# A change to a kernel

A Trainium2 kernel in Tile. Each change is traced through the code before it is run; then its result is given, and at the end why.

## The inputs

From the reference program:

~~~python
D_MODEL = 1024
BATCH = 1
SEQ = 1024
DEPTH = 1
CHUNK = 64
D_MIX = 2 * D_MODEL
SSD_WIDTH = D_MIX // 2
SSD_HEAD_DIM = 64
SSD_HEADS = SSD_WIDTH // SSD_HEAD_DIM
SSD_GROUPS = 2
SSD_HPG = SSD_HEADS // SSD_GROUPS
SSD_STATE = 128
SSD_CONV = 4
SSD_CONV_CH = SSD_WIDTH + 2 * SSD_GROUPS * SSD_STATE
SC_WIDTH = D_MIX - SSD_WIDTH
SC_GROUP_DIM = 64
SC_GROUPS = SC_WIDTH // SC_GROUP_DIM
SC_CONV = 3
IN_COLS = SSD_WIDTH + SSD_CONV_CH + SSD_HEADS + 3 * SC_WIDTH
N_EXPERT_GROUPS = 4
EXPERTS_PER_GROUP = 8
N_EXPERTS = N_EXPERT_GROUPS * EXPERTS_PER_GROUP
TOP_K_IN_GROUP = 2
D_FF_EXPERT = D_MODEL // 2
EXPERT_BLOCK = 128
EPS = 1e-6
kernel_name = "hymba_ssd_shortconv_hiermoe_layer"
_drawn_inputs = setup_inputs
def setup_inputs(seed: int = 0) -> dict:
    key = jax.random.key(seed)
    ks = jax.random.split(key, 24)
    f32 = jnp.float32
    def nrm(k, shape, scale):
        return jax.random.normal(k, shape, f32) * scale
    x = nrm(ks[0], (BATCH, SEQ, D_MODEL), 1.0)
    norm_mix = 1.0 + nrm(ks[1], (DEPTH, D_MODEL), 0.02)
    w_in = nrm(ks[2], (DEPTH, D_MODEL, IN_COLS), D_MODEL ** -0.5)
    ssd_conv_w = nrm(ks[3], (DEPTH, SSD_CONV, SSD_CONV_CH), SSD_CONV ** -0.5)
    ssd_conv_b = nrm(ks[4], (DEPTH, SSD_CONV_CH), 0.01)
    dt0 = jnp.exp(jax.random.uniform(ks[5], (DEPTH, SSD_HEADS), f32,
                                     minval=math.log(1e-3), maxval=math.log(1e-1)))
    dt_bias = dt0 + jnp.log(-jnp.expm1(-dt0))
    a_log = jnp.log(jax.random.uniform(ks[6], (DEPTH, SSD_HEADS), f32, minval=1.0, maxval=16.0))
    d_skip = 1.0 + nrm(ks[7], (DEPTH, SSD_HEADS), 0.1)
    ssd_norm = 1.0 + nrm(ks[8], (DEPTH, SSD_WIDTH), 0.02)
    sc_conv_w = nrm(ks[9], (DEPTH, SC_CONV, SC_WIDTH), SC_CONV ** -0.5)
    sc_norm = 1.0 + nrm(ks[10], (DEPTH, SC_WIDTH), 0.02)
    w_out = nrm(ks[11], (DEPTH, D_MIX, D_MODEL), D_MIX ** -0.5)
    norm_ffn = 1.0 + nrm(ks[12], (DEPTH, D_MODEL), 0.02)
    w_router_group = nrm(ks[13], (DEPTH, D_MODEL, N_EXPERT_GROUPS), D_MODEL ** -0.5)
    w_router_expert = nrm(ks[14], (DEPTH, N_EXPERT_GROUPS, D_MODEL, EXPERTS_PER_GROUP), D_MODEL ** -0.5)
    w_gate = nrm(ks[15], (DEPTH, N_EXPERTS, D_MODEL, D_FF_EXPERT), D_MODEL ** -0.5)
    w_up = nrm(ks[16], (DEPTH, N_EXPERTS, D_MODEL, D_FF_EXPERT), D_MODEL ** -0.5)
    w_down = nrm(ks[17], (DEPTH, N_EXPERTS, D_FF_EXPERT, D_MODEL), D_FF_EXPERT ** -0.5)
    final_norm = 1.0 + nrm(ks[18], (D_MODEL,), 0.02)
    return {"x": x, "norm_mix": norm_mix, "w_in": w_in, "ssd_conv_w": ssd_conv_w,
            "ssd_conv_b": ssd_conv_b, "dt_bias": dt_bias, "a_log": a_log, "d_skip": d_skip,
            "ssd_norm": ssd_norm, "sc_conv_w": sc_conv_w, "sc_norm": sc_norm, "w_out": w_out,
            "norm_ffn": norm_ffn, "w_router_group": w_router_group,
            "w_router_expert": w_router_expert, "w_gate": w_gate, "w_up": w_up,
            "w_down": w_down, "final_norm": final_norm}
def setup_inputs(seed=0):
    import zlib
    import numpy as np
    out = dict(_drawn_inputs(seed))
    spreads = {}
    factors = {'ssd_conv_b': 4.485,
     'ssd_norm': 2.924,
     'sc_norm': 2.709,
     'norm_ffn': 2.813,
     'final_norm': 2.902}
    for name, (base, spread) in spreads.items():
        noise = np.random.default_rng([zlib.crc32(name.encode()), seed]).standard_normal(out[name].shape)
        drawn = base * np.exp(spread * noise) if base else spread * noise
        out[name] = __import__('jax').numpy.asarray(drawn.astype(out[name].dtype))
    for name, factor in factors.items():
        out[name] = (out[name] * factor).astype(out[name].dtype)
    return out
~~~

## The kernel

This version passes the check below.

~~~python
from contextlib import ExitStack
import concourse.bass as bass
import concourse.tile as tile
from concourse import mybir
from concourse._compat import with_exitstack
F32 = mybir.dt.float32
FR = mybir.dt.float32r
BF = mybir.dt.bfloat16
I32 = mybir.dt.int32
AF = mybir.ActivationFunctionType
OP = mybir.AluOpType
AX = mybir.AxisListType
P = 128
T = 1024
D = 1024
TB = 512
NT = 4
KD = D // P
H = 16
HP = 64
NE = 32
NG = 4
EG = 8
FF = 512
CAP = 96
NX = T * 2 // CAP
EPS = 1e-6
BIG = 1e30
FAR = float(1 << 20)
@with_exitstack
def layer(ctx: ExitStack, tc: tile.TileContext, x, norm_mix, w_in, ssd_conv_w, ssd_conv_b, dt_bias,
          a_log, d_skip, ssd_norm, sc_conv_w, sc_norm, w_out, norm_ffn, w_router_group,
          w_router_expert, w_gate, w_up, w_down, final_norm, out):
    nc = tc.nc
    x, out = x[0], out[0]
    w_in, w_out = w_in[0], w_out[0]
    w_gate, w_up, w_down = w_gate[0], w_up[0], w_down[0]
    cst = ctx.enter_context(tc.tile_pool(name="cst", bufs=1))
    rg = ctx.enter_context(tc.tile_pool(name="rg", bufs=1))
    tk = ctx.enter_context(tc.tile_pool(name="tk", bufs=4))
    ps = ctx.enter_context(tc.tile_pool(name="ps", bufs=1, space=bass.MemoryType.PSUM))
    dr = ctx.enter_context(tc.tile_pool(name="dr", bufs=1, space=bass.MemoryType.DRAM))
    ctx.enter_context(tc.manual_schedule())
    def C(shape, name, dt=F32):
        return cst.tile(shape, dt, name=name)
    def region(tag, shape, dt=F32):
        return rg.tile(shape, dt, name=tag, tag=tag)
    def temp():
        return tk.tile([P, 512], F32, name="tk")
    def junk():
        return tk.tile([P, D], BF, name="junk", tag="tk")
    def acc_bank():
        return ps.tile([P, 512], F32, name="acc", bufs=4)
    def sd_bank():
        return ps.tile([P, 512], F32, name="sd", bufs=3)
    def sm_bank():
        return ps.tile([P, 512], F32, name="sm")
    def row_bcast(ap, n, parts=P):
        return bass.AP(tensor=ap.tensor, offset=ap.offset, ap=[[0, parts], [1, n]])
    act, dve, pe, pool, sp = nc.scalar, nc.vector, nc.tensor, nc.gpsimd, nc.sync
    def copy_a(o, i, scale=1.0):
        act.activation(o, i, AF.Copy, scale=scale)
    def stt(o, a, s, b, op0, op1):
        dve.scalar_tensor_tensor(o, a, s, b, op0=op0, op1=op1)
    def tt(o, a, b, op):
        dve.tensor_tensor(o, a, b, op=op)
    def inv_root(o, i, n):
        act.activation(o, i, AF.Sqrt, bias=eps[:o.shape[0]], scale=1.0 / n)
        dve.reciprocal(o, o)
    acT_d = dr.tile([2 * 64, P], F32, name="acT_d")
    rb_d = dr.tile([2 * 16, TB], F32, name="rb_d")
    hg_d = dr.tile([T, D], F32, name="hg_d")
    acc_d = dr.tile([T, D], F32, name="acc_d")
    X = {}
    def load_x(h, tag):
        t = region(tag, [P, NT, D])
        for i in range(NT):
            sp.dma_start(t[:, i], x[h * TB + i * P:h * TB + (i + 1) * P, :])
        return t
    X[0] = load_x(0, "SC")
    prow = temp()
    prow = prow[:, :P]
    for o, n, src in ((0, 8, norm_mix), (8, 48, ssd_conv_w), (56, 12, ssd_conv_b), (68, 8, ssd_norm),
                      (76, 24, sc_conv_w), (100, 8, sc_norm), (108, 8, norm_ffn)):
        act.dma_start(prow[o:o + n, :], bass.AP(tensor=src.tensor, offset=src.offset, ap=[[P, n], [1, P]]))
    WR = region("WR", [P, 2, 2048])
    W = [region(f"W{i}", [P, 2, 1024], FR) for i in range(4)]
    blocks, loads = [], []
    def add_blocks(kind, h, js, w, c0, r0):
        for j in js:
            if kind == "dt" or j % 2 == 0:
                loads.append((w[r0:r0 + D, c0 + j * P:c0 + j * P + (P if kind == "dt" else 2 * P)], KD))
            blocks.append((kind, h, j, len(loads) - 1, 0 if kind == "dt" else j % 2))
    for h in range(2):
        add_blocks("dt", h, [0], w_in, 2560, 0)
        add_blocks("xbc", h, range(12), w_in, 1024, 0)
        for p in range(4):
            for kind, c0 in (("c", 3600), ("v", 4624), ("b", 2576)):
                add_blocks(kind, h, (2 * p, 2 * p + 1), w_in, c0, 0)
        for j in range(8):
            if j % 2 == 0:
                loads.append((w_in[j % 4 * 256:j % 4 * 256 + 512, j // 4 * 512:j // 4 * 512 + 512], 4))
            blocks.append(("z", h, j, len(loads) - 1, j % 2))
        for j0 in (0, 4):
            add_blocks("s", h, range(j0, j0 + 4), w_out, 0, 1024)
            add_blocks("d", h, range(j0, j0 + 4), w_out, 0, 0)
    NB = len(blocks)
    HB = NB // 2
    def load_w(s):
        if s < len(loads):
            src, k = loads[s]
            n = k * src.shape[1]
            sp.dma_start(WR[:, s % 2, 0:n].rearrange("p (k c) -> p k c", k=k), src.rearrange("(k p) c -> p k c", p=P))
    def raw_w(b):
        kind, _, _, s, c = blocks[b]
        if kind == "z":
            return WR[:, s % 2, c * 1024:(c + 1) * 1024]
        if kind == "dt":
            return WR[:, s % 2, 0:1024].rearrange("p (k c) -> p k c", k=KD)[:, :, 0:H]
        return WR[:, s % 2].rearrange("p (k c) -> p k c", k=KD)[:, :, c * P:(c + 1) * P]
    def split_w(b, copy=copy_a):
        if b < NB:
            kind = blocks[b][0]
            o = [W[b % 4][:, i] for i in range(2)]
            if kind == "dt":
                v = o[0].rearrange("p (k c) -> p k c", k=KD)
                o = [v[:, :, 0:H], v[:, :, H:2 * H]]
            elif kind != "z":
                o = [t.rearrange("p (k c) -> p k c", k=KD) for t in o]
            copy(o[0], raw_w(b))
            tt(o[1], raw_w(b), o[0].bitcast(F32), OP.subtract)
    load_w(0)
    load_w(1)
    dtb = C([P, H], "dtb")
    av = C([P, H], "av")
    dsk = C([P, H], "dsk")
    act.dma_start(dtb, row_bcast(dt_bias, H))
    act.dma_start(av, row_bcast(a_log, H))
    act.dma_start(dsk, row_bcast(d_skip, H))
    jp = tk.tile([P, P], I32, name="jp", tag="tk")
    pool.iota(jp, pattern=[[1, P]], base=0, channel_multiplier=-1)
    ident = C([P, P], "ident")
    dve.tensor_scalar(ident, jp, 0.0, None, op0=OP.is_equal)
    upper = C([P, P], "upper")
    dve.tensor_scalar(upper, jp, 0.0, None, op0=OP.is_ge)
    strict = C([P, P], "strict", BF)
    dve.tensor_scalar(strict, jp, 0.0, None, op0=OP.is_gt)
    ones = C([P, P], "ones")
    pool.memset(ones, 1.0)
    sel = temp()[:, 0:P]
    pool.memset(sel, 0.0)
    pool.memset(sel[0:64, 0:P:18], 1.0)
    pool.memset(sel[64:P, 1:P:18], 1.0)
    selw = C([P, P], "selw", FR)
    dve.tensor_copy(selw, sel)
    eps = C([P, 1], "eps")
    pool.memset(eps, EPS)
    hist = C([P, 12, 3], "hist")
    schist = C([P, 8, 2], "schist")
    S = C([P, D], "S")
    dtt = C([P, 64], "dtt")
    adt = C([P, 64], "adt")
    ac = C([P, 64], "ac")
    eac = C([P, 64], "eac")
    dec = C([P, 64], "dec")
    wdt = C([P, 64], "wdt")
    ssx = C([P, 8], "ssx")
    rsx = C([P, 8], "rsx")
    ssz = C([P, 8], "ssz")
    rsz = C([P, 8], "rsz")
    ssh = C([P, NT, 8], "ssh")
    rsh = C([P, 8], "rsh")
    wr2 = C([P, KD, 72], "wr2", FR)
    g2 = C([P, D], "g2")
    lg = C([P, NT, 36], "lg")
    pc = C([P, 116], "pc")
    def PC(i):
        return pc[:, i:i + 1]
    def prep_stats(h, i):
        act.activation(junk(), X[h][:, i], AF.Square, accum_out=ssx[:, h * 4 + i:h * 4 + i + 1])
    def prep_root(h, a, b):
        s = slice(h * 4 + a, h * 4 + b)
        inv_root(rsx[:, s], ssx[:, s], D)
    def prep_scale(h, i):
        dve.tensor_scalar(X[h][:, i], X[h][:, i], rsx[:, h * 4 + i:h * 4 + i + 1], None, op0=OP.mult)
    def halves(o, k, pt, scale):
        copy_a(o[:, 0, k], pt, scale=scale)
        stt(o[:, 1, k], pt, scale, o[:, 0, k].bitcast(F32), OP.mult, OP.subtract)
    def transpose_in(src, k, o, scale):
        pt = sd_bank()
        for i in range(NT):
            pe.transpose(pt[:, i * P:(i + 1) * P], src[:, i, k * P:(k + 1) * P], ident)
        halves(o, k, pt, scale)
    XT, XB, Y, SC, SCT, SST = {}, {}, {}, {}, {}, {}
    TA_IN = ("TA", "TB")
    for i in range(NT):
        prep_stats(0, i)
        prep_root(0, i, i + 1)
        prep_scale(0, i)
        if i == 0:
            pt = sd_bank()
            pe.transpose(pt[:, 0:116], prow[0:116, :], ident[0:116, 0:116])
            dve.tensor_copy(pc, pt[:, 0:116])
    act.activation(av, av, AF.Exp)
    dve.tensor_scalar(av, av, -1.0, None, op0=OP.mult)
    XT[0] = region(TA_IN[0], [P, 2, KD, TB], FR)
    for k in range(KD):
        transpose_in(X[0], k, XT[0], PC(k))
        if k == 0:
            split_w(0)
            load_w(2)
        if k == 3:
            split_w(1)
        if k == 5:
            split_w(2)
    todo, U = {}, {}
    def at(n, f, *a):
        todo.setdefault(n, []).append((f, a))
    def mm_block(o, b, t, start, stop):
        w = W[b % 4].rearrange("p s (k c) -> p s k c", k=KD)
        for k in range(KD):
            pe.matmul(o, w[:, 0, k], t[:, 0, k], start=start and k == 0, stop=False)
            pe.matmul(o, w[:, 0, k], t[:, 1, k], start=False, stop=False)
            pe.matmul(o, w[:, 1, k], t[:, 0, k], start=False, stop=stop and k == KD - 1)
    def mm_dt(o, b, t, k):
        w = W[b % 4][:, 0].rearrange("p (k c) -> p k c", k=KD)[:, k, 0:2 * H]
        for s in range(2):
            pe.matmul(o[0:2 * H, :], w, t[:, s, k], start=k == 0 and s == 0, stop=k == KD - 1 and s == 1)
    def mm_z(o, b, t, u):
        w = W[b % 4].rearrange("p s (k c) -> p s k c", k=2)
        for i in range(NT):
            c = slice(i * P, (i + 1) * P)
            for q in range(2):
                k = 2 * u + q
                pe.matmul(o[i], t[:, 0, k, c], w[:, 0, q], start=k == 0, stop=False)
                pe.matmul(o[i], t[:, 0, k, c], w[:, 1, q], start=False, stop=False)
                pe.matmul(o[i], t[:, 1, k, c], w[:, 0, q], start=False, stop=k == KD - 1)
    def dt_post(h, j, pt):
        U["dt"] = temp()
        dve.tensor_copy(U["dt"][0:2 * H, :], pt[0:2 * H, :])
    def dt_turn(h):
        t = U.pop("dt")
        pt = sd_bank()
        for i in range(NT):
            pe.transpose(pt[:, i * 2 * H:(i + 1) * 2 * H], t[0:2 * H, i * P:(i + 1) * P], ident[0:2 * H, 0:2 * H])
        dt_soft(h, pt)
    def b64(t):
        return t[:, None, :].to_broadcast([P, NT, H])
    def v64(t):
        return t.rearrange("p (c h) -> p c h", c=NT)
    def dt_soft(h, pt):
        dts = temp()
        dt1, dt2, dt3 = (dts[:, i * 64:(i + 1) * 64] for i in range(3))
        pv = pt[:, :128].rearrange("p (c h) -> p c h", c=NT)
        tt(v64(dt1), pv[:, :, 0:H], b64(dtb), OP.add)
        tt(v64(dt1), v64(dt1), pv[:, :, H:2 * H], OP.add)
        stt(dt2, dt1, -1.0, dt1, OP.mult, OP.min)
        act.activation(dt2, dt2, AF.Exp)
        dve.tensor_scalar(dt3, dt2, 1.0, None, op0=OP.add)
        act.activation(dtt, dt3, AF.Ln)
        dve.tensor_scalar(dt3, dt3, -1.0, None, op0=OP.add)
        dve.tensor_scalar(adt, dt3, 0.0, None, op0=OP.is_equal)
        tt(dt3, dt3, adt, OP.add)
        dve.reciprocal(dt3, dt3)
        tt(dt3, dt3, dt2, OP.mult)
        tt(dtt, dtt, dt3, OP.mult)
        tt(adt, adt, dt2, OP.mult)
        tt(dtt, dtt, adt, OP.add)
        dve.tensor_scalar(dt1, dt1, 0.0, None, op0=OP.max)
        tt(dtt, dtt, dt1, OP.add)
        tt(v64(adt), v64(dtt), b64(av), OP.mult)
    CUM = {}
    def cum_mm(h):
        pt = CUM[h] = sd_bank()
        pe.matmul(pt[:, 0:64], upper, adt, start=True, stop=True)
        pe.matmul(pt[:, 64:128], ones, adt, start=True, stop=True)
        pe.matmul(pt[0:64, 128:256], adt, upper, start=True, stop=True)
    def cum_out(h):
        pt = CUM.pop(h)
        acT = temp()[0:64, 0:P]
        dve.tensor_copy(acT, pt[0:64, 128:256])
        pool.dma_start(acT_d[h * 64:(h + 1) * 64, :], acT)
        dve.tensor_copy(ac, pt[:, 0:64])
        tt(wdt, pt[:, 64:128], ac, OP.subtract)
        act.activation(eac, pt[:, 0:64], AF.Exp)
        act.activation(dec, pt[:, 64:128], AF.Exp)
        act.activation(wdt, wdt, AF.Exp)
        tt(wdt, wdt, dtt, OP.mult)
    def xbc_post(h, i, pt):
        o = XB[h][:, i]
        def w(q):
            return PC(8 + q * 12 + i)
        act.activation(o, pt, AF.Identity, bias=PC(56 + i), scale=w(3))
        for s in (1, 2, 3):
            stt(o[:, s:], pt[:, :TB - s], w(3 - s), o[:, s:], OP.mult, OP.add)
        if h == 0:
            dve.tensor_copy(hist[:, i], pt[:, TB - 3:])
        else:
            for s in (1, 2, 3):
                stt(o[:, :s], hist[:, i, 3 - s:], w(3 - s), o[:, :s], OP.mult, OP.add)
        LATE.append(o)
    LATE = []
    def xbc_silu():
        while LATE:
            o = LATE.pop()
            act.activation(o, o, AF.Silu)
    CSB = {}
    def c_post(h, j, pt):
        CSB[j] = temp()
        copy_a(CSB[j], pt)
    def v_post(h, j, pt):
        t = U["cv"][:, j % 2]
        if h == 1:
            dve.tensor_copy(t[:, 0:2], schist[:, j])
        tt(t[:, 2:], pt, CSB.pop(j), OP.mult)
        if h == 0:
            dve.tensor_copy(schist[:, j], t[:, TB:])
        copy_a(SC[h][:, j], t[:, 2:], scale=PC(92 + j))
        stt(SC[h][:, j], t[:, 1:TB + 1], PC(84 + j), SC[h][:, j], OP.mult, OP.add)
        stt(SC[h][:, j], t[:, 0:TB], PC(76 + j), SC[h][:, j], OP.mult, OP.add)
    SQ, SUM = {}, {}
    def parts(t):
        hi, lo = (tk.tile([P, 512], FR, name="part", tag="tk") for _ in range(2))
        copy_a(hi, t)
        tt(lo, t, hi.bitcast(F32), OP.subtract)
        return hi, lo
    def b_post(h, j, pt):
        tt(SC[h][:, j], SC[h][:, j], pt, OP.mult)
        act.activation(pt, SC[h][:, j], AF.Square)
        SQ[j] = parts(pt)
    def sc_sum(h, j):
        if j == 0:
            SUM[h] = sm_bank()
        for s, q in enumerate(SQ.pop(j)):
            pe.matmul(SUM[h][0:16, :], selw[:, j * 16:(j + 1) * 16], q, start=j == 0 and s == 0, stop=j == 7 and s == 1)
    RB = {}
    def sc_root(h):
        gs = temp()[0:16, :]
        inv_root(gs, SUM.pop(h)[0:16, :], 64)
        pool.dma_start(rb_d[h * 16:(h + 1) * 16, :], gs)
        RB[h] = region("P1", [P, KD, TB])
        for s in range(2):
            src = rb_d[h * 16 + s:h * 16 + s + 1, :]
            pool.dma_start(RB[h][s * 64:(s + 1) * 64],
                           bass.AP(tensor=src.tensor, offset=src.offset, ap=[[0, 64], [2 * TB, KD], [1, TB]]))
    def sc_norm_out(h, js):
        if js[0] == 0:
            SCT[h] = region(TA_IN[1 - h], [P, 2, KD, TB], FR)
        for j in js:
            o = SC[h][:, j]
            stt(o, o, PC(100 + j), RB[h][:, j], OP.mult, OP.mult)
            copy_a(SCT[h][:, 0, j], o)
        for j in js:
            tt(SCT[h][:, 1, j], SC[h][:, j], SCT[h][:, 0, j].bitcast(F32), OP.subtract)
    def ssd_seg_load(h, u):
        c, g = divmod(u, 2)
        src = acT_d[h * 64 + c * 16 + g * 8:h * 64 + c * 16 + g * 8 + 8, :]
        pool.dma_start(U["seg"][:, u % 3], row_bcast(src, 8 * P).rearrange("p (h l) -> p h l", h=8))
    def hd(t):
        return t.rearrange("p (h d) -> p h d", h=8)
    def per_head(t, c, g):
        a = t[:, c * H + g * 8:c * H + g * 8 + 8]
        return a[:, :, None].to_broadcast([P, 8, HP])
    def ssd_t(h, u):
        c, g = divmod(u, 2)
        cs = slice(c * P, (c + 1) * P)
        seg = U["seg"][:, u % 3]
        pt, pb = sd_bank(), sd_bank()
        for i in range(4):
            pe.transpose(pt[:, i * P:(i + 1) * P], XB[h][:, g * 4 + i, cs], ident)
        pe.transpose(pb[:, 0:P], XB[h][:, 8 + g, cs], ident)
        pe.matmul(pb[:, P:2 * P], XB[h][:, 8 + g, cs], XB[h][:, 10 + g, cs], start=True, stop=True)
        for r in range(8):
            k = c * H + g * 8 + r
            act.activation(seg[:, r], seg[:, r], AF.Relu, bias=ac[:, k:k + 1], scale=-1.0)
        act.activation(seg, seg, AF.Exp, scale=-1.0)
        U["t", u] = pt, pb
    def ssd_e(h, u):
        c, g = divmod(u, 2)
        pt, pb = U.pop(("t", u))
        w = U["xw"][:, u % 2]
        seg = U["seg"][:, u % 3]
        tt(U["CB"][:, u % 2], pb[:, P:2 * P], upper, OP.mult)
        copy_a(U["Bt"][:, u % 2], pb[:, 0:P])
        tt(seg, seg, U["CB"][:, u % 2][:, None, :].to_broadcast([P, 8, P]), OP.mult)
        tt(hd(w[:, 0]), hd(pt), per_head(dtt, c, g), OP.mult)
        tt(hd(w[:, 1]), hd(pt), per_head(wdt, c, g), OP.mult)
        tt(hd(w[:, 2]), hd(pt), dsk[:, g * 8:g * 8 + 8][:, :, None].to_broadcast([P, 8, HP]), OP.mult)
    def ssd_m(h, u):
        c, g = divmod(u, 2)
        w = U["xw"][:, u % 2]
        seg = U["seg"][:, u % 3]
        yd = sd_bank()
        for r in range(8):
            pe.matmul(yd[:, r * HP:(r + 1) * HP], seg[:, r], w[:, 0, r * HP:(r + 1) * HP], start=True, stop=True)
        yo = None
        if h or c:
            yo = sd_bank()
            pe.matmul(yo, XB[h][:, 10 + g, c * P:(c + 1) * P], S[:, g * 512:(g + 1) * 512], start=True, stop=True)
        st = None
        if not (h and c == NT - 1):
            st = sd_bank()
            pe.matmul(st, U["Bt"][:, u % 2], w[:, 1], start=True, stop=True)
        U["m", u] = yd, yo, st
    def ssd_post(h, u):
        c, g = divmod(u, 2)
        yd, yo, st = U.pop(("m", u))
        w = U["xw"][:, u % 2]
        gsl = slice(g * 512, (g + 1) * 512)
        y = Y[h][:, c, gsl]
        if yo is None:
            tt(y, yd, w[:, 2], OP.add)
            copy_a(S[:, gsl], st)
            return
        tt(hd(y), hd(yo), per_head(eac, c, g), OP.mult)
        tt(y, y, yd, OP.add)
        tt(y, y, w[:, 2], OP.add)
        if st is not None:
            tt(hd(S[:, gsl]), hd(S[:, gsl]), per_head(dec, c, g), OP.mult)
            tt(S[:, gsl], S[:, gsl], st, OP.add)
    def z_post(h, j, pt):
        if j % 4 == 3:
            for i in range(NT):
                zs = temp()
                act.activation(zs, pt[i], AF.Silu)
                y = Y[h][:, i, j // 4 * 512:(j // 4 + 1) * 512]
                tt(y, y, zs, OP.mult)
    def y_norm(h, g):
        s = slice(g * 4, g * 4 + 4)
        sq = junk()
        for i in range(NT):
            act.activation(sq[:, :512], Y[h][:, i, g * 512:(g + 1) * 512], AF.Square,
                           accum_out=ssz[:, g * 4 + i:g * 4 + i + 1])
        inv_root(rsz[:, s], ssz[:, s], 512)
        for i in range(NT):
            y = Y[h][:, i, g * 512:(g + 1) * 512]
            dve.tensor_scalar(y, y, rsz[:, g * 4 + i:g * 4 + i + 1], None, op0=OP.mult)
    def y_out(h, g):
        if g == 0:
            SST[h] = region(TA_IN[h], [P, 2, KD, TB], FR)
        for k in range(g * 4, g * 4 + 4):
            transpose_in(Y[h], k, SST[h], PC(68 + k))
    OUT, HT, LG, XR = {}, {}, {}, {}
    def o_room(h):
        U["ring"] = region("P2", [P, 8, 512])
    def ring(kind, j):
        o, n = ((0, 1), (1, 3), (4, 2), (6, 2))[kind]
        return U["ring"][:, o + j % n]
    def rows(t):
        return t.rearrange("p (i c) -> p i c", i=NT)
    def dram_cols(t, h, j):
        return t[h * TB:(h + 1) * TB, j * P:(j + 1) * P].rearrange("(i p) c -> p i c", p=P)
    def x_load(h, j):
        sp.dma_start(rows(ring(0, j)), dram_cols(x, h, j))
    def x_turn(h, j):
        pt = sd_bank()
        xr = ring(0, j)
        for i in range(NT):
            pe.transpose(pt[:, i * P:(i + 1) * P], xr[:, i * P:(i + 1) * P], ident)
        copy_a(ring(1, j), pt)
    def o_post(h, j, pt):
        tt(ring(1, j), ring(1, j), pt, OP.add)
        if not (h == 1 and j == KD - 1):
            HT[j] = parts(ring(1, j))
    def h_logits(h, j):
        if j == 0:
            LG[h] = sm_bank()
        if h == 1 and j == KD - 1:
            pe.matmul(LG[h][0:72, :], R["wr7"], ring(1, j), start=False, stop=True)
            return
        for s, q in enumerate(HT.pop(j)):
            pe.matmul(LG[h][0:72, :], wr2[:, j], q, start=j == 0 and s == 0, stop=h == 0 and j == KD - 1 and s == 1)
    def h_turn(h, j):
        pt = sd_bank()
        ht = ring(1, j)
        for i in range(NT):
            pe.transpose(pt[:, i * P:(i + 1) * P], ht[:, i * P:(i + 1) * P], ident)
        c = slice(j * P, (j + 1) * P)
        tt(rows(ring(2, j)), rows(pt), g2[:, None, c].to_broadcast([P, NT, P]), OP.mult)
        copy_a(ring(3, j), pt)
        sp.dma_start(dram_cols(hg_d, h, j), rows(ring(2, j)))
        sp.dma_start(dram_cols(acc_d, h, j), rows(ring(3, j)))
    def h_stats(h, j):
        sq = junk()
        for i in range(NT):
            act.activation(sq[:, :P], ring(3, j)[:, i * P:(i + 1) * P], AF.Square,
                           accum_out=ssh[:, i, j:j + 1])
    def h_root(h):
        s = slice(h * 4, h * 4 + 4)
        dve.tensor_reduce(rsh[:, s, None], ssh, axis=AX.X, op=OP.add)
        inv_root(rsh[:, s], rsh[:, s], D)
    def h_rows(h):
        U["lgT"] = temp()[0:72, :]
        copy_a(U["lgT"], LG.pop(h)[0:72, :])
    def h_cols(h):
        pt = sd_bank()
        for i in range(NT):
            pe.transpose(pt[:, i * 72:(i + 1) * 72], U["lgT"][:, i * P:(i + 1) * P], ident[0:72, 0:72])
        v = pt[:, 0:NT * 72].rearrange("p (i e) -> p i e", i=NT)
        dve.tensor_copy(lg, v[:, :, 0:36])
        tt(lg, lg, v[:, :, 36:72], OP.add)
    R = {}
    def route_load():
        R["val"] = C([P, NT, 2, 3, NE], "val")
        wr = R["wr"] = R["val"].rearrange("p i k a e -> p (i k a e)")[:, 0:KD * 36].rearrange("p (k e) -> p k e", k=KD)
        for o, n, src in ((0, NG, w_router_group[0]),) + tuple(
                (NG + EG * g, EG, w_router_expert[0, g]) for g in range(NG)):
            pool.dma_start(wr[:, :, o:o + n], src.rearrange("(k p) e -> p k e", p=P))
        pool.dma_start(g2, row_bcast(norm_ffn, D))
    def route_const():
        R["onesb"] = C([P, P], "onesb", BF)
        pool.memset(R["onesb"], 1.0)
        ii = tk.tile([P, P], I32, name="ii", tag="tk")
        pool.iota(ii, pattern=[[1, P]], base=0, channel_multiplier=0)
        R["slot"] = C([P, P], "slot")
        dve.tensor_copy(R["slot"], ii)
        R["rev"] = C([P, NE], "rev")
        dve.tensor_scalar(R["rev"], R["slot"][:, :NE], -1.0, float(NE), op0=OP.mult, op1=OP.add)
        it = C([P, 8], "it", I32)
        pool.iota(it, pattern=[[P, 8]], base=1, channel_multiplier=1)
        R["tok"] = C([P, 8], "tok")
        dve.tensor_copy(R["tok"], it)
        R["E"] = C([P, 8, 2, NE], "E", BF)
        R["M"] = C([P, 8, NE], "M", BF)
        R["M0"] = C([P, NE], "M0", BF)
        R["gate"] = C([P, 8, 2], "gate")
        R["pos"] = C([P, 8, 2], "pos")
        R["tab"] = C([CAP, 3, NE], "tab")
        R["idx"] = C([CAP, NE], "idx", I32)
        R["tmp"] = C([P, NT, NE], "tmp")
        R["lem"] = C([P, NT, NE], "lem")
        R["sm"] = C([P, NT, 8], "smalls")
        wr = R["wr"]
        for k in range(KD):
            pool.tensor_scalar(wr[:, k], wr[:, k], PC(108 + k), None, op0=OP.mult)
        R["wr7"] = C([P, 72], "wr7")
        pool.memset(R["wr7"], 0.0)
        pool.tensor_copy(R["wr7"][:, 0:36], wr[:, KD - 1])
        copy_a(wr2[:, :, 0:36], wr)
        tt(wr2[:, :, 36:72], wr, wr2[:, :, 0:36].bitcast(F32), OP.subtract)
    def one(i):
        return R["sm"][:, :, i:i + 1]
    def first(o, v, n, m):
        dve.tensor_reduce(m, v, axis=AX.X, op=OP.max)
        t = R["tmp"][:, :, :n]
        tt(t, v, m.to_broadcast([P, NT, n]), OP.is_ge)
        tt(t, t, R["rev"][:, None, :n].to_broadcast([P, NT, n]), OP.mult)
        dve.tensor_reduce(one(7), t, axis=AX.X, op=OP.max)
        tt(o, t, one(7).to_broadcast([P, NT, n]), OP.is_equal)
    def route_choose(h):
        lem = R["lem"]
        oh4 = lem[:, :, 0:NG]
        first(oh4, lg[:, :, 0:NG], NG, one(0))
        pen = R["tmp"][:, :, 0:NG]
        dve.tensor_scalar(pen, oh4, -1.0, BIG, op0=OP.add, op1=OP.mult)
        g8 = [P, NT, NG, EG]
        tt(lem.rearrange("p i (g e) -> p i g e", g=NG), lg[:, :, NG:].rearrange("p i (g e) -> p i g e", g=NG),
           pen[:, :, :, None].to_broadcast(g8), OP.add)
        E = R["E"][:, h * 4:h * 4 + 4]
        first(E[:, :, 0], lem, NE, one(2))
        stt(lem, E[:, :, 0], -1e8 * BIG, lem, OP.mult, OP.add)
        first(E[:, :, 1], lem, NE, one(3))
        tt(R["M"][:, h * 4:h * 4 + 4], E[:, :, 0], E[:, :, 1], OP.add)
    def route_gates(h):
        E = R["E"][:, h * 4:h * 4 + 4]
        ex = R["tmp"][:, :, 0:NG]
        r = rsh[:, h * 4:h * 4 + 4][:, :, None]
        tt(ex, lg[:, :, 0:NG], one(0).to_broadcast([P, NT, NG]), OP.subtract)
        tt(ex, ex, r.to_broadcast([P, NT, NG]), OP.mult)
        tt(one(4), one(3), one(2), OP.subtract)
        tt(one(4), one(4), r, OP.mult)
        act.activation(ex, ex, AF.Exp)
        act.activation(one(4), one(4), AF.Exp)
        dve.tensor_reduce(one(1), ex, axis=AX.X, op=OP.add)
        dve.tensor_scalar(one(5), one(4), 1.0, None, op0=OP.add)
        tt(one(5), one(5), one(1), OP.mult)
        g = R["gate"][:, h * 4:h * 4 + 4]
        dve.reciprocal(g[:, :, 0:1], one(5))
        tt(g[:, :, 1:2], g[:, :, 0:1], one(4), OP.mult)
        for k in range(2):
            v = R["val"][:, :, k]
            tt(v[:, :, 1], E[:, :, k], g[:, :, k:k + 1].to_broadcast([P, NT, NE]), OP.mult)
            tt(v[:, :, 2], E[:, :, k], r.to_broadcast([P, NT, NE]), OP.mult)
    def route_pos_mm(h):
        M = R["M"]
        pt = R["pp"] = sd_bank()
        for i in range(NT):
            o = pt[:, i * NE:(i + 1) * NE]
            if h:
                pe.matmul(o, R["onesb"], R["M0"], start=True, stop=False)
            for q in range(i):
                pe.matmul(o, R["onesb"], M[:, h * 4 + q], start=(not h) and q == 0, stop=False)
            pe.matmul(o, strict, M[:, h * 4 + i], start=(not h) and i == 0, stop=True)
        if not h:
            tt(R["M0"], M[:, 0], M[:, 1], OP.add)
            tt(R["M0"], R["M0"], M[:, 2], OP.add)
            tt(R["M0"], R["M0"], M[:, 3], OP.add)
    def route_pos(h):
        E = R["E"][:, h * 4:h * 4 + 4]
        tok = R["tok"][:, h * 4:h * 4 + 4]
        for k in range(2):
            tt(R["val"][:, :, k, 0], E[:, :, k], tok[:, :, None].to_broadcast([P, NT, NE]), OP.mult)
        pt = R.pop("pp")[:, 0:NT * NE].rearrange("p (i e) -> p i e", i=NT)
        for k in range(2):
            tt(R["tmp"], E[:, :, k], pt, OP.mult)
            dve.tensor_reduce(R["pos"][:, h * 4:h * 4 + 4, k:k + 1], R["tmp"], axis=AX.X, op=OP.add)
    def route_hot(h):
        R["oh"] = []
        for k in range(2):
            o = temp().rearrange("p (i s) -> p i s", i=NT)
            R["oh"].append(o)
            for i in range(NT):
                dve.tensor_scalar(o[:, i, :CAP], R["slot"][:, :CAP], R["pos"][:, h * 4 + i, k:k + 1], None,
                                  op0=OP.is_equal)
    def route_tab(h, a, b):
        pt = R["tp"] = sd_bank()
        n = 0
        for k in range(2):
            for i in range(NT):
                pe.matmul(pt[:CAP, 0:(b - a) * NE], R["oh"][k][:, i, :CAP], R["val"][:, i, k, a:b].rearrange("p a e -> p (a e)"),
                          start=n == 0, stop=n == 7)
                n += 1
    def route_tab_out(h, a, b):
        pt = R.pop("tp")[:CAP, 0:(b - a) * NE].rearrange("p (a e) -> p a e", a=b - a)
        tab = R["tab"][:, a:b]
        if h == 0:
            dve.tensor_copy(tab, pt)
        else:
            tt(tab, tab, pt, OP.add)
    def route_index():
        t = R["tmp"][:CAP, 0]
        dve.tensor_scalar(t, R["tab"][:, 0], 0.0, FAR, op0=OP.is_equal, op1=OP.mult)
        stt(R["idx"], R["tab"][:, 0], -1.0, t, OP.add, OP.add)
    order = [("g", 0), ("u", 0)]
    for e in range(NE):
        if e + 1 < NE - 1:
            order += [("g", e + 1), ("u", e + 1)]
        order += [("d", e)]
        if e == NE - 2:
            order += [("g", e + 1), ("u", e + 1)]
    HALVES = [("SC", 0), ("SC", 1), ("P1", 0), ("P1", 1), ("Y", 0), ("Y", 1), ("TA", 0), ("TA", 1), ("TA", 2),
              ("TA", 3), ("WR", 0), ("WR", 1), ("P2", 0), ("P2", 1), ("N", 0)]
    NR = len(HALVES)
    raw = {}
    def raw_half(q):
        tag, i = HALVES[q % NR]
        if tag not in raw:
            raw[tag] = region(tag, [P, {"TA": 8192, "N": 2048}.get(tag, 4096)])
        return raw[tag][:, i * 2048:(i + 1) * 2048]
    def load_m(q):
        if q < 2 * len(order):
            kind, e = order[q // 2]
            k = 4 if kind == "d" else 8
            src = {"g": w_gate, "u": w_up, "d": w_down}[kind][e]
            c = q % 2 * 2048
            sp.dma_start(raw_half(q), src.rearrange("(p k) f -> p (k f)", k=k)[:, c:c + 2048])
    def split_hi(c):
        copy_a(TAB[:, c % 4, 0], raw_half(c // 2)[:, c % 2 * 1024:(c % 2 + 1) * 1024])
    def split_lo(c):
        tt(TAB[:, c % 4, 1], raw_half(c // 2)[:, c % 2 * 1024:(c % 2 + 1) * 1024], TAB[:, c % 4, 0].bitcast(F32),
           OP.subtract)
    def split_m(c):
        if c < 4 * len(order):
            split_hi(c)
            split_lo(c)
            if c % 2:
                load_m(c // 2 + NR)
    for h in range(2):
        b0 = h * HB + 1
        at(b0 + 1, dt_turn, h)
        at(b0 + 3, cum_mm, h)
        at(b0 + 4, cum_out, h)
        for u in range(8):
            at(b0 + 11 + 3 * u, ssd_seg_load, h, u)
            at(b0 + 13 + 3 * u, ssd_t, h, u)
            at(b0 + 14 + 3 * u, ssd_e, h, u)
            at(b0 + 15 + 3 * u, ssd_m, h, u)
            at(b0 + 16 + 3 * u, ssd_post, h, u)
        at(b0 + 37, sc_root, h)
        for j in range(0, 8, 2):
            at(b0 + 40 + j // 4, sc_norm_out, h, (j, j + 1))
        for g in range(2):
            at(b0 + 41 + 4 * g, y_norm, h, g)
            at(b0 + (44, 47)[g], y_out, h, g)
        at(b0 + 43, o_room, h)
        for j in range(8):
            nd = b0 + 48 + j + (4 if j > 3 else 0)
            at(nd - 2, x_load, h, j)
            at(nd - 1, x_turn, h, j)
        if h == 1:
            for q, n in enumerate((44, 44, 45, 46, 47, 49, 55, 56, 57, 57, 58, 58)):
                at(b0 + n, load_m, q)
            at(b0 + 47, load_m, 14)
        if h == 0:
            at(b0 + 46, lambda: X.__setitem__(1, load_x(1, "SC")))
            for i in range(NT):
                at(b0 + 50 + i // 2, prep_stats, 1, i)
            at(b0 + 52, prep_root, 1, 0, 4)
            for i in range(NT):
                at(b0 + 53, prep_scale, 1, i)
            at(b0 + 56, lambda: XT.__setitem__(1, region(TA_IN[1], [P, 2, KD, TB], FR)))
            for k in range(KD):
                at(b0 + 56 + k // 2, lambda k=k: transpose_in(X[1], k, XT[1], PC(k)))
            at(b0 + 28, route_load)
            at(b0 + 38, route_const)
            e0 = b0 + HB + 2
            at(e0 + 1, h_root, 0)
            at(e0 + 2, h_rows, 0)
            at(e0 + 3, h_cols, 0)
            at(e0 + 4, route_choose, 0)
            at(e0 + 6, route_pos_mm, 0)
            at(e0 + 7, route_pos, 0)
            at(e0 + 7, route_gates, 0)
            at(e0 + 8, route_hot, 0)
            at(e0 + 10, route_tab, 0, 0, 3)
            at(e0 + 10, route_tab_out, 0, 0, 3)
    post = {"dt": dt_post, "xbc": xbc_post, "c": c_post, "v": v_post, "b": b_post, "z": z_post, "d": o_post}
    for n in range(NB):
        kind, h, j = blocks[n][:3]
        if n % HB == 0:
            XB[h] = region(TA_IN[1 - h], [P, 12, TB])
        if n % HB == 12:
            p1 = region("P1", [P, 28, P])
            U["seg"] = p1[:, 0:24].rearrange("p (u h) l -> p u h l", u=3)
            U["Bt"], U["CB"] = p1[:, 24:26], p1[:, 26:28]
            p2 = region("P2", [P, 2 * (TB + 2) + 6 * 512])
            U["cv"] = p2[:, 0:2 * (TB + 2)].rearrange("p (j t) -> p j t", j=2)
            U["xw"] = p2[:, 2 * (TB + 2):].rearrange("p (u a c) -> p u a c", u=2, a=3)
            if h == 0:
                pool.memset(U["cv"][:, :, 0:2], 0.0)
            SC[h] = region("SC", [P, KD, TB])
            Y[h] = region("Y", [P, NT, D])
        xbc_silu()
        if n:
            kp, hp, jp_, pp = last
            if kp in post:
                post[kp](hp, jp_, pp)
        if kind in ("s", "d"):
            if kind == "s":
                OUT[j] = acc_bank()
            pt = OUT[j] if kind == "s" else OUT.pop(j)
            mm_block(pt, n, SCT[h] if kind == "s" else SST[h], kind == "s", kind == "d")
        elif kind == "z":
            pt = [acc_bank() for i in range(NT)] if j % 4 == 0 else last[3]
            mm_z(pt, n, XT[h], j % 4)
        elif kind == "dt":
            pt = acc_bank()
            for k in range(KD):
                mm_dt(pt, n, XT[h], k)
        else:
            pt = acc_bank()
            mm_block(pt, n, XT[h], True, True)
        if n + 3 < NB and blocks[n + 3][4] == 0:
            load_w(blocks[n + 3][3] + 1)
        split_w(n + 3)
        for f, a in todo.pop(n, []):
            f(*a)
        last = kind, h, j, pt
        if kind == "b":
            at(n + 1 + (j < 7), sc_sum, h, j)
        if kind == "d":
            if n + 1 < NB:
                at(n + 1, h_logits, h, j)
                at(n + 1, h_turn, h, j)
            if n + 2 < NB:
                at(n + 2, h_stats, h, j)
    o_post(*last[1:])
    h_logits(1, KD - 1)
    h_rows(1)
    h_turn(1, KD - 1)
    h_cols(1)
    route_choose(1)
    TAB = region("TB", [P, 4, 2, 1024], FR)
    split_hi(0)
    route_pos_mm(1)
    h_stats(1, KD - 2)
    h_stats(1, KD - 1)
    route_pos(1)
    route_hot(1)
    route_tab(1, 0, 1)
    route_tab_out(1, 0, 1)
    route_index()
    load_m(12)
    load_m(13)
    split_hi(1)
    def more_count():
        pt = sd_bank()
        for i in range(8):
            pe.matmul(pt[:, 0:NE], R["onesb"], R["M"][:, i], start=i == 0, stop=i == 7)
        return pt
    def more_blocks(pt):
        nb, sa, sb = R["tmp"][:, 0], R["tmp"][:, 1], R["tmp"][:, 2]
        dve.tensor_scalar(nb, pt[:, 0:NE], float(CAP), None, op0=OP.is_gt)
        for i in range(2, (T - 1) // CAP + 1):
            stt(nb, pt[:, 0:NE], float(CAP * i), nb, OP.is_gt, OP.add)
        src, dst = nb, sa
        for d in (1, 2, 4, 8, 16):
            dve.tensor_copy(dst[:, :d], src[:, :d])
            tt(dst[:, d:], src[:, d:], src[:, :NE - d], OP.add)
            src, dst = dst, (sb if dst is sa else sa)
        R["nb"], R["cum"] = nb, src
    def more_list():
        R["nx"] = C([1, 1], "nx", I32)
        dve.tensor_copy(R["nx"], R["cum"][0:1, NE - 1:NE])
        R["xe"], R["xr"] = C([P, NX], "xe"), C([P, NX], "xr")
        t = R["val"].rearrange("p i k a e -> p (i k a) e")[:, :NX]
        tt(t, R["cum"][:, None, :].to_broadcast([P, NX, NE]), R["slot"][:, 0:NX][:, :, None].to_broadcast([P, NX, NE]),
           OP.is_le)
        dve.tensor_reduce(R["xe"][:, :, None], t, axis=AX.X, op=OP.add)
        tt(t, t, R["nb"][:, None, :].to_broadcast([P, NX, NE]), OP.mult)
        dve.tensor_reduce(R["xr"][:, :, None], t, axis=AX.X, op=OP.add)
        tt(R["xr"], R["slot"][:, 0:NX], R["xr"], OP.subtract)
        dve.tensor_scalar(R["xr"], R["xr"], 1.0, float(CAP), op0=OP.add, op1=OP.mult)
        dve.tensor_scalar(R["xe"], R["xe"], float(NE - 1), None, op0=OP.min)
    def more_block(b):
        f = region("P1", [P, 4096])
        e_f, r_f = f[:, 0:1], f[:, 1:2]
        dve.tensor_copy(e_f, R["xe"][:, bass.ds(b, 1)])
        dve.tensor_copy(r_f, R["xr"][:, bass.ds(b, 1)])
        e_i = tk.tile([P, 512], I32, name="tk", tag="tk")
        dve.tensor_copy(e_i[0:1, 0:1], e_f[0:1])
        ev = sp.value_load(e_i[0:1, 0:1], min_val=0, max_val=NE - 1)
        w = {}
        for kind, src, tag, k in (("g", w_gate, "SC", 8), ("u", w_up, "WR", 8), ("d", w_down, "Y", 4)):
            w[kind] = region(tag, [P, 4096])
            sp.dma_start(w[kind], src[bass.ds(ev, 1)].rearrange("e (p k) f -> p (e k f)", k=k))
        sel, oh = f[:, 32:64], f[:, 128:128 + CAP]
        dve.tensor_scalar(sel, R["slot"][:, 0:NE], e_f, None, op0=OP.is_equal)
        pt = sd_bank()
        n = 0
        for i in range(8):
            for k in range(2):
                t, m = f[:, 256:256 + NE], f[:, 64:65]
                tt(t, R["E"][:, i, k], sel, OP.mult)
                dve.tensor_reduce(m, t, axis=AX.X, op=OP.add)
                v = f[:, 66:69]
                tt(v[:, 0:1], m, R["tok"][:, i:i + 1], OP.mult)
                tt(v[:, 1:2], m, R["gate"][:, i, k:k + 1], OP.mult)
                tt(v[:, 2:3], m, rsh[:, i:i + 1], OP.mult)
                q = f[:, 69:70]
                tt(q, R["pos"][:, i, k:k + 1], r_f, OP.subtract)
                dve.tensor_scalar(oh, R["slot"][:, :CAP], q, None, op0=OP.is_equal)
                pe.matmul(pt[:CAP, 0:3], oh, v, start=n == 0, stop=n == 15)
                n += 1
        tab, far = f[:CAP, 70:73], f[:CAP, 73:74]
        dve.tensor_copy(tab, pt[:CAP, 0:3])
        dve.tensor_scalar(far, tab[:, 0:1], 0.0, FAR, op0=OP.is_equal, op1=OP.mult)
        idx = tk.tile([P, 512], I32, name="tk", tag="tk")[:CAP, 0:1]
        stt(idx, tab[:, 0:1], -1.0, far, OP.add, OP.add)
        z = region("W0", [P, 2, D])
        pool.memset(z[:CAP, 0], 0.0)
        pool.indirect_dma_start(out=z[:CAP, 0], out_offset=None, in_=hg_d,
                                in_offset=bass.IndirectOffsetOnAxis(ap=idx, axis=0),
                                bounds_check=T - 1, oob_is_err=False)
        xt = region("W1", [P, KD, CAP])
        for s in range(2):
            pt = sd_bank()
            for k in range(4):
                pe.transpose(pt[:, k * CAP:(k + 1) * CAP], z[:CAP, 0].rearrange("t (q k) -> t k q", k=KD)[:, s * 4 + k],
                             ident[:CAP, :CAP])
            copy_a(xt[:, s * 4:s * 4 + 4], pt[:, 0:4 * CAP].rearrange("p (k t) -> p k t", k=4))
        pg, pu = acc_bank(), acc_bank()
        for pt, kind in ((pg, "g"), (pu, "u")):
            for k in range(KD):
                pe.matmul(pt[:CAP], xt[:, k], w[kind][:, k * 512:(k + 1) * 512], start=k == 0, stop=k == KD - 1)
        sg, hid = f[:CAP, 512:1024], f[:CAP, 1024:1536]
        act.activation(sg, pg[:CAP], AF.Silu, scale=tab[:, 2:3])
        stt(hid.rearrange("p (k q) -> p q k", q=P), pu[:CAP].rearrange("p (q k) -> p q k", k=4), tab[:, 2:3],
            sg.rearrange("p (q k) -> p q k", k=4), OP.mult, OP.mult)
        pt = sd_bank()
        for k in range(4):
            pe.transpose(pt[:, k * CAP:(k + 1) * CAP], hid[:, k * P:(k + 1) * P], ident[:CAP, :CAP])
        ht = f[:, 1536:1536 + 4 * CAP].rearrange("p (k t) -> p k t", k=4)
        copy_a(ht, pt[:, 0:4 * CAP].rearrange("p (k t) -> p k t", k=4))
        for n in range(2):
            pt = acc_bank()
            for k in range(4):
                c = k * 1024 + n * 512
                pe.matmul(pt[:CAP], ht[:, k], w["d"][:, c:c + 512], start=k == 0, stop=k == 3)
            act.activation(z[:CAP, 1, n * 512:(n + 1) * 512], pt[:CAP], AF.Copy, scale=tab[:, 1:2])
        pool.indirect_dma_start(out=acc_d, out_offset=bass.IndirectOffsetOnAxis(ap=idx, axis=0),
                                in_=z[:CAP, 1], in_offset=None, bounds_check=T - 1, oob_is_err=False,
                                compute_op=OP.add)
    GX = region("W3", [CAP, 2, D])
    XTE = [region(f"W{i}", [P, 2, KD, CAP], FR) for i in range(2)]
    HTE = region("W2", [P, 2, 2, 4, CAP], FR)
    YE = [S[:CAP], g2[:CAP]]
    pool.memset(GX, 0.0)
    def gather(e):
        if e < NE:
            pool.indirect_dma_start(
                out=GX[:, e % 2], out_offset=None, in_=hg_d,
                in_offset=bass.IndirectOffsetOnAxis(ap=R["idx"][:, e:e + 1], axis=0),
                bounds_check=T - 1, oob_is_err=False)
    def turned(o, pt):
        v = pt[:, 0:4 * CAP].rearrange("p (k t) -> p k t", k=4)
        copy_a(o[:, 0], v)
        tt(o[:, 1], v, o[:, 0].bitcast(F32), OP.subtract)
    def tok_trans(e):
        if e < NE:
            g = GX[:, e % 2].rearrange("t (q k) -> t k q", k=KD)
            for s in range(2):
                pt = acc_bank()
                for k in range(4):
                    pe.transpose(pt[:, k * CAP:(k + 1) * CAP], g[:, s * 4 + k], ident[:CAP, :CAP])
                turned(XTE[e % 2][:, :, s * 4:s * 4 + 4], pt)
    PS, SG, HID = {}, {}, {}
    def mm_gu(c, kind, e):
        r = c % 4
        if r == 0:
            PS[kind, e] = acc_bank()[:CAP]
        pt = PS[kind, e]
        w = TAB[:, c % 4].rearrange("p s (k f) -> p s k f", k=2)
        a = XTE[e % 2]
        for q in range(2):
            k = 2 * r + q
            pe.matmul(pt, a[:, 0, k], w[:, 0, q], start=k == 0, stop=False)
            pe.matmul(pt, a[:, 0, k], w[:, 1, q], start=False, stop=False)
            pe.matmul(pt, a[:, 1, k], w[:, 0, q], start=False, stop=k == KD - 1)
    def mm_d(c, e):
        k = c % 4
        if k == 0:
            PS["d", e] = [sd_bank()[:CAP], sd_bank()[:CAP]]
        w = TAB[:, c % 4].rearrange("p s (n f) -> p s n f", n=2)
        a = HTE[:, e % 2]
        for n, pt in enumerate(PS["d", e]):
            pe.matmul(pt, a[:, 0, k], w[:, 0, n], start=k == 0, stop=False)
            pe.matmul(pt, a[:, 0, k], w[:, 1, n], start=False, stop=False)
            pe.matmul(pt, a[:, 1, k], w[:, 0, n], start=False, stop=k == 3)
    def silu_gate(e):
        SG[e] = temp()[:CAP]
        act.activation(SG[e], PS.pop(("g", e)), AF.Silu, scale=R["tab"][:, 2, e:e + 1])
    def hidden(e):
        HID[e] = temp()[:CAP]
        stt(HID[e].rearrange("p (k q) -> p q k", q=P), PS.pop(("u", e)).rearrange("p (q k) -> p q k", k=4),
            R["tab"][:, 2, e:e + 1], SG.pop(e).rearrange("p (q k) -> p q k", k=4), OP.mult, OP.mult)
    def hid_trans(e):
        hid = HID.pop(e)
        pt = sm_bank()
        for k in range(4):
            pe.transpose(pt[:, k * CAP:(k + 1) * CAP], hid[:, k * P:(k + 1) * P], ident[:CAP, :CAP])
        turned(HTE[:, e % 2], pt)
    def down_out(e):
        y = YE[e % 2]
        for n, pt in enumerate(PS.pop(("d", e))):
            act.activation(y[:, n * 512:(n + 1) * 512], pt, AF.Copy, scale=R["tab"][:, 1, e:e + 1])
        pool.indirect_dma_start(
            out=acc_d, out_offset=bass.IndirectOffsetOnAxis(ap=R["idx"][:, e:e + 1], axis=0),
            in_=y, in_offset=None, bounds_check=T - 1, oob_is_err=False, compute_op=OP.add)
    gather(0)
    gather(1)
    split_lo(0)
    split_lo(1)
    load_m(NR)
    split_m(2)
    tok_trans(0)
    h_root(1)
    route_gates(1)
    split_m(3)
    gather(2)
    between = {}
    for e in range(NE):
        g, u, d = (4 * order.index((kind, e)) for kind in "gud")
        between.setdefault(g + 4, []).append((silu_gate, e))
        between.setdefault(u + 4, []).append((hidden, e))
        between.setdefault(u + {0: 6, NE - 2: 6, NE - 1: 4}.get(e, 10), []).append((hid_trans, e))
        if e:
            between.setdefault(3 if e == 1 else u - 6, []).append((tok_trans, e))
            between.setdefault(3 if e == 1 else u - 6, []).append((gather, e + 2))
        if e < NE - 1:
            between.setdefault(d + 4, []).append((down_out, e))
    for c in range(4 * len(order)):
        kind, e = order[c // 4]
        if kind == "d":
            mm_d(c, e)
        else:
            mm_gu(c, kind, e)
        if c == 1:
            route_tab(1, 1, 3)
            route_tab_out(1, 1, 3)
        for f, x in between.pop(c + 1, []):
            f(x)
        split_m(c + 4)
        if c == 34:
            cnt = more_count()
        elif c == 38:
            more_blocks(cnt)
        elif c == 46:
            more_list()
    for f, x in between.pop(4 * len(order), []):
        f(x)
    assert not between, between
    down_out(NE - 1)
    with tc.For_i(0, nc.values_load(R["nx"], min_val=0, max_val=NX), 1) as b:
        more_block(b)
    fin = [region(t, [P, 4, D]) for t in ("Y", "SC")]
    fo = [region(t, [P, 4, D]) for t in ("P1", "WR")]
    fg = region("W3", [P, D])
    act.dma_start(fg, row_bcast(final_norm, D))
    for i in range(8):
        sp.dma_start(fin[i // 4][:, i % 4], acc_d[i * P:(i + 1) * P, :])
    for i in range(8):
        t, o = fin[i // 4][:, i % 4], fo[i // 4][:, i % 4]
        act.activation(junk(), t, AF.Square, accum_out=ssx[:, i:i + 1])
        inv_root(rsx[:, i:i + 1], ssx[:, i:i + 1], D)
        stt(o, t, rsx[:, i:i + 1], fg, OP.mult, OP.mult)
        sp.dma_start(out[i * P:(i + 1) * P, :], o)
_INS = ["x", "norm_mix", "w_in", "ssd_conv_w", "ssd_conv_b", "dt_bias", "a_log", "d_skip", "ssd_norm",
        "sc_conv_w", "sc_norm", "w_out", "norm_ffn", "w_router_group", "w_router_expert", "w_gate",
        "w_up", "w_down", "final_norm"]
_OUTS = [((1, T, D), "float32")]
def kernel(**inputs):
    import numpy as np
    import concourse.bacc as bacc
    from concourse.bass_utils import run_bass_kernel_spmd
    nc = bacc.Bacc("TRN2", target_bir_lowering=False, num_devices=1, dynamic_dma_scratch_size=8192)
    arrays, args = {}, []
    for name in _INS:
        a = np.ascontiguousarray(inputs[name])
        arrays[f"in_{name}_dram"] = a
        args.append(nc.dram_tensor(f"in_{name}_dram", a.shape, mybir.dt.from_np(a.dtype), kind="ExternalInput").ap())
    for i, (shape, dtype) in enumerate(_OUTS):
        dt = mybir.dt.from_np(np.dtype(dtype))
        args.append(nc.dram_tensor(f"out_{i}_dram", shape, dt, kind="ExternalOutput").ap())
    with tile.TileContext(nc) as tc:
        layer(tc, *args)
    r = run_bass_kernel_spmd(nc, [arrays], core_ids=[0])
    return r.results[0]["out_0_dram"]
~~~

## The check

Each version is built for the chip and then run in the instruction-level simulator with its race detector on. The run must end, and the outputs must be finite and agree with the reference within bounds. A version can fail by a data race, a semaphore race, a deadlock, NaN or inf, wrong values, a read of memory that it has not written, or a refusal by the build. The simulator fills memory that was never written with NaN and refuses most reads of bytes that still belong to an earlier tile. Tile gives a tile its slot at its first write; tiles of one tag take their slots in the order in which the code first writes them, while other ready work may be reordered; a deadlock over slots is found when the kernel is built. The race detector takes semaphore waits and drains, with what follows from them, as order. Queue order serves between TensorE's matmuls and transposes, except in the row-tile case below; on another engine it does not order a compute instruction's write after an earlier compute instruction's read, whatever the distance. It also counts as data races, when nothing orders them, two engines on one PSUM bank and 32-partition quadrant, reads included; two matmuls from different row tiles of one tiling mode into one bank and quadrant; and two Pool instructions in which different Q7 cores both read or both write the same 16 partitions, the cores being counted from each operand's start partition. A wait on an engine's compute instruction covers its earlier compute instructions. Most reads of SBUF or PSUM bytes last written under another tensor's name are refused, padding included.

## Change 1, to the kernel above

~~~diff
--- before.py
+++ after.py
@@ -968,7 +968,7 @@
             between.setdefault(3 if e == 1 else u - 6, []).append((tok_trans, e))
             between.setdefault(3 if e == 1 else u - 6, []).append((gather, e + 2))
         if e < NE - 1:
-            between.setdefault(d + 4, []).append((down_out, e))
+            between.setdefault(d + (9 if e < NE - 3 else 4), []).append((down_out, e))
     for c in range(4 * len(order)):
         kind, e = order[c // 4]
         if kind == "d":
~~~

### Trace

1. The one hunk moves `down_out(e)` from key `d + 4` to `d + 9` for `e < 29`; experts 29 and 30 keep `d + 4`. It touches the lifetime of `PS["d", e]` (two tiles of tag `sd`, `bufs=3`), the buffers `YE = [S, g2]`, the scatter-add into `acc_d`, and the ScalarE and Pool queue order.

2. The order list. `order` begins g0, u0, g1, u1, d0, g2, u2, d1. For 1 ≤ e ≤ 30, g_e is at index 3e−1 and u_e at 3e. For e ≤ 29, d_e is at 3e+4. At e = 29, `e + 1 < NE - 1` holds no longer (30 < 31 is true, so g30, u30 are still added before d29); d29 is at 91. At e = 30 nothing is added before d30, so d30 = 92, g31 = 93, u31 = 94, d31 = 95. The total is 96 entries, c = 0..383.

3. Timing. Key K is popped at `between.pop(c + 1, [])`, after the matmuls of c = K−1. With d = 12e+16, `mm_d` runs at c = d..d+3. Before, `down_out` came after c = d+3; now it comes after c = d+8. For e = 0: d = 16, `down_out` after c = 24, next `mm_d` first at c = 28. For e = 14: d = 184, after c = 192, next at 196. For e = 28: d = 352, after c = 360, d29 at 364. For e = 29: d = 364, key 368, popped after c = 367, ahead of d30 at c = 368. For e = 30: key 372. All keys are within range, so `assert not between` holds.

4. Can the `sd` slots deadlock? `mm_d` takes two tiles at `k == 0`. With three slots, the second tile of expert e+1 needs a tile of expert e released, which requires `down_out(e)`'s activations. Those are issued at c = d+8, before d+12. Other `sd_bank()` users in the loop: `route_tab` at c = 1, and `more_count` at c = 34, read by `more_blocks` at c = 38.

5. The c = 34 window by hand. d1 = 28, holding two slots from c = 28. Before, both were evacuated after c = 31. Now `down_out(1)` has key 37, after c = 36. At c = 34 `more_count` takes a third tile. The live tiles are then d1's two and `cnt`: three, equal to `bufs=3`. Expert 0's two were read after c = 24. If slots were handed out in rotation: d0 takes a, b; d1 takes c, a; `cnt` takes b, which d0 freed; d2 at c = 40 takes c, a, both freed after c = 36; d3 at c = 52 takes b, freed by `more_blocks` at c = 38. A free pool gives the same fit. No slot waits on a later instruction.

6. Do the activations wait on anything later? They read `pt`, finished at c = d+3, and `R["tab"][:, 1]`, completed by `route_tab_out(1, 1, 3)` at c = 1. They write `YE[e % 2]`, last read by the scatter of e−2, issued earlier in program order. Tile orders that write after the DMA's read with a semaphore, since `S` and `g2` are tracked tiles.

7. Neighbours at the new key. d_e + 9 = 12e+25. `silu_gate(e+2)` has key g+4 = 12(e+2) = 12e+24, and `hidden(e+2)` has key 12e+28. `hid_trans(e+1)` has key u+10 = 12e+22, and `tok_trans(e+3)` and `gather(e+5)` have key u−6 = 12e+30. Key 12e+25 is therefore unshared. On ScalarE the two copies follow `split_hi` of chunk c+3 and precede that of c+4; these touch `TAB` and the raw halves, not `YE` or `sd`. ScalarE reads `sd` banks while TensorE writes `acc` banks in `mm_gu`, which are different tiles and so different banks.

8. Scatter order on `acc_d`. The Trainium skill, DMA: Bandwidth & Descriptors, states that an accumulating DMA loses a concurrent write to the same bytes unless the later one waits for the earlier one's semaphore. The scatters still come in order of e: key 361 (e = 28), 368, 372, then the final `down_out(NE - 1)`. Each writes the tracked DRAM tile `acc_d`, so Tile puts a write-after-write wait between them. The spacing of 28 and 29 shrinks to 7 chunks, which only lengthens a wait. The gathers read `hg_d` and write `GX`, so they are independent.

9. Values. `PS.pop(("d", e))` still finds its key, as `PS["d", e]` is set at c = d. `YE`, the gate column and `R["idx"]` are unchanged during the loop. No new space is allocated.

10. Weighing. The riskiest point is c = 34, where `more_count` takes an `sd` tile while expert 1's two banks are still held. `bufs=3` in `sd_bank` covers it exactly, and the guard `e < NE - 3` keeps the back-to-back d29 and d30 safe. No fault was found; the version is expected to pass.

Verdict before the run: it passes the check (chance of passing: 92 in 100).

### Result

The version passed the check.

## Why change 1 passed

A near version deadlocked:

~~~text
DeadlockException: Deadlock detected!
Tile sd_10049 (needed by I-10053, InstMatmult from kernel.py::927) is waiting for a slot of tag 'sd' (without tag= or offset=, a tile's tag is its name) of pool 'ps' (bufs=3); all of that tag's slots are held by sd_10007, sd_10008, sd_10048.
If the tiles on a line above must be live at the same time, raise bufs= for their tag or give some of them another tag.
  line 1025, in kernel: with tile.TileContext(nc) as tc:
~~~

From that version to this one:

~~~diff
--- before.py
+++ after.py
@@ -969,5 +969,5 @@
             between.setdefault(3 if e == 1 else u - 6, []).append((gather, e + 2))
         if e < NE - 1:
-            between.setdefault(d + (9 if e < NE - 2 else 4), []).append((down_out, e))
+            between.setdefault(d + (9 if e < NE - 3 else 4), []).append((down_out, e))
     for c in range(4 * len(order)):
         kind, e = order[c // 4]
~~~

The change holds an expert's two `sd` PSUM tiles five chunks longer, and `sd_bank` has only `bufs=3`. The deciding rule comes from the code and the message: the live `sd` tiles may not exceed three, so `down_out(e)` must be issued before the next `mm_d` writes its second tile.

For e ≤ 28 the down blocks lie 12 chunks apart. Key `d + 9` runs after c = d+8, ahead of c = d+12. The tail differs: d29 is entry 91 (c = 364) and d30 is entry 92 (c = 368), back to back. The guard `e < NE - 3` keeps expert 29 at key 368, popped after c = 367.

The near version uses `e < NE - 2`, which gives expert 29 key 373. At c = 368 `mm_d` needs two tiles while expert 29 still holds two. The message shows that count: `sd_10049` waits while `sd_10007`, `sd_10008` and `sd_10048` hold all slots. The message names no experts, but expert 29's key is the only difference from the passing version, and the count at c = 368 gives expert 29's pair and expert 30's first tile as the holders. The releasing activations are written on ScalarE behind `split_hi` of chunk 372, which overwrites the part of `TAB` that the blocked `mm_d` at c = 368 still has to read; `manual_schedule` keeps that order, so the build deadlocks and gives no program.

The other tight point is c = 34, where `more_count` takes the third slot beside expert 1's pair. That makes exactly three.

The trace in hindsight. Steps 3 and 4 decided it: key 368 is popped ahead of d30 at c = 368, and step 10 named the guard. Step 5 correctly counted three live tiles at c = 34.

Step 2 is false in "At e = 29, `e + 1 < NE - 1` holds no longer": 30 < 31 is true. Its parenthesis and the indices 91 to 95 are right. Step 9 is false in saying that `YE` and the gate column are unchanged during the loop: `route_tab_out(1, 1, 3)` adds into the gate column at c = 1, and every `down_out` writes `YE`. The gate column is complete before the first `down_out` in both versions, so the values do not change.

Steps 6 and 8 rested on Tile's tracking of `S`, `g2` and `acc_d`, which is not printed. The race detector found nothing there; a chip run was not run. Step 5's rotation of slots was a guess, but the count does not depend on it.

To carry over. When the evacuation of PSUM tiles is moved later in a hand-ordered schedule, count the live tiles of that tag against `bufs` at every later first write. Include the irregular last trips, where the spacing shrinks, and one-off users of the same tag.
